# A change to a kernel

A Trainium2 kernel in raw Bass. Each change is traced through the code before it is run; then its result is given, and at the end why.

## The inputs

From the reference program:

~~~python
D_MODEL = 1024
BATCH = 1
SEQ = 512
DEPTH = 2
RW_HEADS = 8
RW_HEAD_DIM = 64
RW_WIDTH = RW_HEADS * RW_HEAD_DIM
RW_DECAY_RANK = 64
RW_ICLR_RANK = 64
RW_GATE_RANK = 128
RW_COLS = 3 * RW_WIDTH + RW_DECAY_RANK + RW_ICLR_RANK + RW_GATE_RANK
RW_GN_EPS = 64e-5
RET_HEADS = 4
RET_QK_DIM = 64
RET_V_DIM = 128
RET_QK_WIDTH = RET_HEADS * RET_QK_DIM
RET_V_WIDTH = RET_HEADS * RET_V_DIM
RET_COLS = 2 * RET_QK_WIDTH + 2 * RET_V_WIDTH
RET_CHUNK = 128
ROPE_BASE = 10000.0
SG_GROUPS = 4
SG_CHUNK = 128
SG_WIDTH = 512
SG_GROUP_DIM = SG_WIDTH // SG_GROUPS
SG_COLS = 2 * SG_WIDTH
N_BRANCH = 3
BRANCH_WIDTH = 512
GATE_COLS = N_BRANCH * D_MODEL
IN_COLS = RW_COLS + RET_COLS + SG_COLS + GATE_COLS
D_FF = 2816
CONV_WIDTH = 3
EPS = 1e-6
DEPTH_2 = 1
MEM_LEN = 256
HEAD_DIM = 64
CONV_CH = D_MODEL // 4
ATTN_HEADS = (3 * D_MODEL // 4) // HEAD_DIM
ATTN_WIDTH = ATTN_HEADS * HEAD_DIM
MIX_WIDTH = CONV_CH + ATTN_WIDTH
IN_WIDTH = 2 * CONV_CH + 3 * ATTN_WIDTH
MEM_HEADS = 4
def setup_inputs(seed=0):
    out = dict(first_inputs(seed))
    for name, value in second_inputs(seed + 1).items():
        if name != "x":
            out[name + "_2"] = value
    return out
def setup_inputs(seed=0):
    import zlib
    import numpy as np
    out = dict(_drawn_inputs(seed))
    spreads = {}
    factors = {'rw_w_up': 8.0,
     'rw_a0': 2.961,
     'rw_k_k': 3.79,
     'rw_k_a': 2.928,
     'rw_lnx_g': 2.936,
     'sg_ln_g': 3.261,
     'sg_ln_b': 5.347,
     'conv_ln_g_2': 3.464,
     'conv_ln_b_2': 4.935,
     'conv_out_g_2': 4.209,
     'xattn_norm_g_2': 8.0,
     'mem_norm_g_2': 8.0,
     'b_group_2': 26.408,
     'b_router_2': 58.08,
     'final_norm_g_2': 7.918,
     'moe_norm_g_2': 8.0}
    for name, (base, spread) in spreads.items():
        noise = np.random.default_rng([zlib.crc32(name.encode()), seed]).standard_normal(out[name].shape)
        drawn = base * np.exp(spread * noise) if base else spread * noise
        out[name] = __import__('jax').numpy.asarray(drawn.astype(out[name].dtype))
    for name, factor in factors.items():
        out[name] = (out[name] * factor).astype(out[name].dtype)
    return out
~~~

## The kernel

This version passes the check below. Parts that the changes do not touch are left out, as marked.

~~~python
from contextlib import ExitStack
import numpy as np
import concourse.bass as bass
from concourse import mybir
F32 = mybir.dt.float32
F32R = mybir.dt.float32r
ALU = mybir.AluOpType
ACT = mybir.ActivationFunctionType
AX = mybir.AxisListType
P = 128
D = 1024
S = 512
# ... lines 13 to 15 left out
RW_T = 14
PAIRS = RW_W // P
C = 64
# ... lines 19 to 23 left out
DECAY = float(np.exp(-0.5))
RET_HEADS = 4
SG_GROUPS = 4
# ... lines 27 to 40 left out
LCOLS = {}
_n = 0
for _name, _k in (("mu", 14), ("w0", 4), ("a0", 4), ("k_k", 4), ("k_a", 4), ("r_k", 4),
                  ("lnx_g", 4), ("lnx_b", 4), ("norm2_g", 8)):
    LCOLS[_name] = (_n, _n + _k)
# ... lines 46 to 70 left out
def next_cols(T, sync, which):
    sync.dma_start(T.lc[:, :], pick(T.dram["layer_cols"], which)).then_inc(T.sems["next"]["cols"], 16)
# ... lines 73 to 83 left out
def rsqrt(act, sem, before, out, sums, scale, eps):
    act.activation(out, sums, ACT.Ln, bias=eps, scale=scale).then_inc(sem, 1)
    act.wait_ge(sem, before + 1)
    act.activation(out, out, ACT.Exp, scale=-0.5).then_inc(sem, 1)
FRONT_CHUNKS = 17
FRONT_SEMS = ("w_full*2 w_hi w_lo done half took*2 clock mean_ready "
              "ret_loaded masks_loaded rotated swapped*4 scored decayed summed squared sq_summed rooted ret_done "
# ... lines 91 to 97 stand in the diff
        def at(home, skip, name, *shape, dt=F32):
            return over(nc, home + skip * 1024, "front_" + name, *shape, dt=dt)
        y_sg, y_rw, p, alpha, runs, beta, bonus, spare = homes
        self.early_hi = at(p, 0, "early_hi", KD, S, dt=F32R)
        early_lo = at(p, 16, "early_lo_a", 4, S, dt=F32R), at(y_sg, 0, "early_lo_b", 4, S, dt=F32R)
        scaled = at(runs, 0, "scaled_a", 4, S), at(beta, 0, "scaled_b", 4, S)
        self.early_lo = lambda k: early_lo[k // 4][:, k % 4, :]
        self.scaled = lambda k: scaled[k // 4][:, k % 4, :]
        self.r = at(spare, 16, "r", S)
        self.qk, self.g = at(alpha, 0, "qk", 4, S), at(runs, 0, "g", 4, S)
        self.vt, self.decay = at(spare, 0, "vt", 4, S), at(y_rw, 0, "decay", RET_HEADS, S)
        self.cossin, self.ret_tmp = at(spare, 8, "cossin", 2, S), at(spare, 12, "ret_tmp", 2, S)
        self.sc, self.rstd = at(spare, 16, "sc", 4, S), at(spare, 24, "rstd", S)
        self.swapped = at(spare, 18, "swapped", 4, S)
# ... lines 112 to 117 stand in the diff
        self.sq, self.rk = at(spare, 18, "sq", 2, S), over(nc, T.w_home + (12 + KD) * 256 * 4, "front_rk", 2, S)
FRONT_ORDER = (0, 1, 2, 3, 4, 5, 6, 9, 10, 11, 12, 13, 14, 15, 16, 7, 8)
TOKEN_CHUNKS = (2, 3, 7, 8)
RW_FIRST, U_FIRST = 18, 30
def token_chunk(c):
    return c in TOKEN_CHUNKS
def front_tile(n):
    return n if n < RW_FIRST else (4, 0, 5, 1, 6, 2, 7, 3, 8, 9, 10, 11)[n - RW_FIRST]
def front_phase(nc, T, f, stale, weights, layer, R, homes, y_ret, y_sg):
    p, nxt = R.p, T.sems["next"]
    jobs, half = 2 * FRONT_CHUNKS, KD // 2
    col = lambda name, j: T.lc[:, LCOLS[name][0] + j:LCOLS[name][0] + j + 1]
    B = FrontWork(nc, T, homes)
    qk, vt, g, u, v = B.qk, B.vt, B.g, y_sg, B.v
    def h_parts(n):
        if Z_JOBS <= n < EARLY_JOBS:
            return (lambda k: B.early_hi[:, k, :]), B.early_lo
        return (lambda k: T.h_hi[:, k, :]), (lambda k: T.h_lo[:, k, :])
    with ExitStack() as ctx:
        def part(name, *shape, dt=F32):
            return ctx.enter_context(nc.sbuf_tensor(f"front_{name}", [P, *shape], dt))
# ... lines 139 to 144 stand in the diff
            if token_chunk(c):
                return T.w[:, s, t * half * 256:(t + 1) * half * 256].rearrange("p (k c) -> p k c", k=half)
            return T.w[:, s, 0:KD * 256].rearrange("p (k c) -> p k c", k=KD)[:, :, t * P:t * P + P]
        def split(w, c, t):
# ... lines 149 to 154 left out
        def _(sync):
# ... lines 156 to 158 left out
            sync.dma_start(R.masks[:, :, :], T.dram["rmask"]).then_inc(f["masks_loaded"], 16)
# ... lines 160 to 165 left out
            for c in range(2, FRONT_CHUNKS):
                sync.wait_ge(f["w_lo"], 2 * (c - 2) + 2)
                sync.dma_start(T.w[:, c % 2, 0:KD * 256], weights(FRONT_ORDER[c])).then_inc(f["w_full"][c % 2], 16)
                if c in (2, 3):
                    for t in range(2):
                        sync.wait_ge(f["took"][t], c - 1)
                        swap_halves(sync, B.swapped[:, 2 * (c - 2) + t, :], qk[:, 2 * (c - 2) + t, :],
                                    f["swapped"][2 * (c - 2) + t])
                if c == 10:
                    sync.wait_ge(f["ret_done"], RET_HEADS)
                    sync.dma_start(B.up[:, :], R.up()[:, 0, :]).then_inc(f["prep_loaded"], 16)
# ... lines 177 to 181 left out
        def _(pool):
# ... lines 183 to 192 left out
            def grow(j):
                pool.wait_ge(f["run_ready"], 2 * j + 2)
                pool.wait_ge(f["rk_ready"], j + 1)
                nc.gpsimd.tensor_tensor(p[:, 4 + j, :], p[:, 4 + j, :], B.w[:, j, :], ALU.mult)
                nc.gpsimd.tensor_tensor(by_chunk(p[:, j, :]), by_chunk(p[:, j, :]), R.runs[:, j, :, 1:C + 1],
                                        ALU.mult).then_inc(f["grown"], 1)
            nc.gpsimd.memset(mean128[:, :], 1.0 / P).then_inc(f["mean_ready"], 1)
            for n in range(jobs):
                low(n)
                if n in (21, 22, 23, 24):
# ... lines 203 to 208 stand in the diff
                c, t = n // 2, n % 2
                pe.wait_ge(f["w_hi"], n + 1)
                hi, lo = split(w_hi, c, t), split(w_lo, c, t)
                h_hi, h_lo = h_parts(n)
                if n == Z_JOBS:
                    pe.wait_ge(f["early_hi"], KD)
                    pe.wait_ge(f["early_lo"], KD)
                for m in range(4):
                    bank = T.ps[m // 2][:, (m % 2) * 256:(m % 2) * 256 + 256]
                    if t == 0 and m % 2 == 0:
                        pe.wait_ge(f["took"][m // 2], c)
# ... lines 220 to 229 left out
            def feature_job(n):
                c, t = n // 2, n % 2
                pe.wait_ge(f["took"][t], c)
                pe.wait_ge(f["w_hi"], n + 1)
                h_hi, h_lo = h_parts(n)
                if n == EARLY_JOBS:
                    pe.wait_ge(f["copied_hi"], KD)
                    pe.wait_ge(f["copied_lo"], KD)
# ... lines 238 to 253 left out
            def values(h):
                if h == 0:
                    for t in range(2):
                        pe.wait_ge(f["took"][t], 4)
# ... lines 258 to 270 left out
            def mix(group):
                if group == 0:
                    pe.wait_ge(f["w_masked"], 1)
                    pe.wait_ge(f["normed"], 4)
                for m in range(4):
                    mm = nc.tensor.matmul(T.ps[2 + group][:, m * P:m * P + P], v[:, m, group * P:group * P + P],
                                          B.wsT[:, group * P:group * P + P], start=True, stop=True)
                mm.then_inc(f["mixed"], 1)
            def decay_and_rate(j):
# ... lines 280 to 284 left out
                else:
                    pe.wait_ge(f["decay_ready"], j)
                    pe.wait_ge(f["rate_ready"], j)
# ... lines 288 to 291 left out
            def sum_kk(j):
                if j:
                    pe.wait_ge(f["guarded"], j)
                else:
                    pe.wait_ge(f["decay_ready"], PAIRS)
                    pe.wait_ge(f["rate_ready"], PAIRS)
                pe.wait_ge(f["kk_squared"], j + 1)
                nc.tensor.matmul(T.ps[6][:, :], T.head_ones[:, :], B.sq[:, j % 2, :], start=True, stop=True).then_inc(
                    f["kk_summed"], 1)
            def sum_rk(j):
                if j:
                    pe.wait_ge(f["rk_taken"], j)
                pe.wait_ge(f["rk_ready"], j + 1)
# ... lines 305 to 327 left out
        def _(act):
            def high(n):
# ... lines 330 to 334 left out
                nc.scalar.copy(split(w_hi, c, t), raw(c, t)).then_inc(f["w_hi"], 1)
            def high_h(ks):
                for k in ks:
                    act.wait_ge(f["h_scaled"], k + 1)
                    nc.scalar.copy(B.early_hi[:, k, :], B.scaled(k)).then_inc(f["early_hi"], 1)
            def keep_high_h(ks):
                act.wait_ge(f["done"], Z_JOBS)
                for k in ks:
                    act.wait_ge(f["early_hi"], k + 1)
                    nc.scalar.copy(T.h_hi[:, k, :], B.early_hi[:, k, :].bitcast(F32)).then_inc(f["copied_hi"], 1)
            def take_tokens(n, b):
# ... lines 346 to 353 left out
                return nc.scalar.copy(out, bank)
            def take(n):
                c, bank = n // 2, T.ps[n % 2][:, :]
                if c < 2:
                    return nc.scalar.copy(qk[:, n, :], bank)
                if c < 6:
# ... lines 360 to 366 stand in the diff
            def root(h):
                act.wait_ge(f["sq_summed"], h + 1)
                if h:
                    act.wait_ge(f["ret_done"], h)
                rsqrt(act, f["rooted"], 2 * h, B.rstd[:, :], T.ps[7][:, :], 1.0, T.eps(EPS))
            def low_rank():
                act.wait_ge(f["shifted"], 2)
# ... lines 374 to 376 left out
            def decay_and_rate(j):
                act.wait_ge(f["decay_summed"], j + 1)
                nc.scalar.activation(B.w[:, j, :], T.ps[6][:, :], ACT.Sigmoid, bias=col("w0", j)).then_inc(
                    f["decay_ready"], 1)
                act.wait_ge(f["rate_summed"], j + 1)
                nc.scalar.activation(B.a[:, j, :], T.ps[7][:, :], ACT.Sigmoid, bias=col("a0", j)).then_inc(
                    f["rate_ready"], 1)
            def grow(j):
                act.wait_ge(f["scanned"], j + 1)
                nc.scalar.activation(R.runs[:, j, :, 1:C + 1], by_chunk(B.w[:, j, :]), ACT.Exp,
                                     scale=-DECAY).then_inc(f["run_ready"], 1)
                nc.scalar.activation(B.w[:, j, :], B.w[:, j, :], ACT.Exp, scale=DECAY).then_inc(f["run_ready"], 1)
# ... lines 389 to 392 left out
            def root_kk(j):
                act.wait_ge(f["guarded"], j + 1)
                norm = B.norm[:, j % 2, :]
                nc.scalar.activation(norm, norm, ACT.Ln, scale=2.0 ** 17).then_inc(f["kk_rooted"], 1)
                act.wait_ge(f["kk_rooted"], 2 * j + 1)
                nc.scalar.activation(norm, norm, ACT.Exp, scale=-0.5, bias=T.half_17ln2[:, :]).then_inc(
                    f["kk_rooted"], 1)
            def take_rk(j):
                if j == 0:
                    act.wait_ge(f["mixed"], SG_GROUPS)
                act.wait_ge(f["rk_summed"], j + 1)
                nc.scalar.copy(R.bonus[:, j, :], T.ps[7][:, :]).then_inc(f["rk_taken"], 1)
            high(0)
            high(1)
            rsqrt(act, f["r_rooted"], 0, B.r[:, :], T.ps[6][:, :], 1.0 / D, T.eps(EPS))
            for n in range(jobs):
                c, t = n // 2, n % 2
                if n == 8:
                    act.wait_ge(f["early_lo"], KD)
                if token_chunk(c) and t == 1:
                    act.wait_ge(f["half"], TOKEN_CHUNKS.index(c) + 1)
                    take_tokens(n, 0).then_inc(f["took"][0], 1)
# ... lines 415 to 417 left out
                if token_chunk(c):
                    if t == 1:
                        take_tokens(n, 1).then_inc(f["took"][1], 1)
                else:
                    take(n).then_inc(f["took"][t], 1)
# ... lines 423 to 432 left out
                if n == 18:
                    root_tokens()
                if n in (19, 20, 21, 22):
                    decay_and_rate(n - 19)
# ... lines 437 to 442 stand in the diff
                    take_rk((n - 25) // 2)
        @block.vector
        def _(dve):
            link = Chain(dve, f["clock"])
            def rotate(t):
# ... lines 448 to 451 left out
                dve.sem_inc(f["rotated"], 1)
# ... lines 453 to 460 left out
            def head_out(h):
                dve.wait_ge(f["rooted"], 2 * h + 2)
                link(nc.vector.tensor_tensor(B.ret_tmp[:, 0, :], T.ps[6][:, :], B.rstd[:, :], ALU.mult))
                dve.wait_ge(f["took"][h % 2], 5 + h // 2)
                nc.vector.tensor_tensor(y_ret[:, h, :], B.ret_tmp[:, 0, :], g[:, h, :], ALU.mult).then_inc(
                    f["ret_done"], 1)
            def shift(t, n, d):
                dve.wait_ge(f["took"][n % 2], n // 2 + 1)
                nc.vector.tensor_tensor(d[:, 1:S], p[:, t, 0:S - 1], p[:, t, 1:S], ALU.subtract)
                link(nc.vector.tensor_scalar(d[:, 0:1], p[:, t, 0:1], -1.0, None, ALU.mult))
                nc.vector.scalar_tensor_tensor(out=p[:, t, :], in0=d, scalar=col("mu", t), in1=p[:, t, :],
# ... lines 472 to 477 stand in the diff
                link(nc.vector.bn_stats(stats[:, m, :], v[:, m, :]))
                nc.vector.bn_aggr(mv[:, m, :], stats[:, m, :]).then_inc(f["stats"], 1)
            def centre(m):
                dve.wait_ge(f["sg_rooted"], 2)
                nc.vector.tensor_scalar(v[:, m, :], v[:, m, :], mv[:, m, 0:1], sg_rstd[:, m:m + 1], ALU.subtract,
                                        ALU.mult).then_inc(f["centred"], 1)
            def mix_tmp(group):
# ... lines 485 to 493 stand in the diff
                nc.vector.tensor_tensor(y_sg[:, group, :], mix_tmp(group), u[:, group, :], ALU.mult)
            def scan(j):
                dve.wait_ge(f["decay_ready"], j + 1)
# ... lines 497 to 514 stand in the diff
                                               op0=ALU.mult, op1=ALU.mult).then_inc(f["rk_ready"], 1)
            def guard(j):
                dve.wait_ge(f["kk_summed"], j + 1)
# ... lines 518 to 532 stand in the diff
                dve.wait_ge(f["r_rooted"], 2)
                for k in range(KD):
                    nc.vector.scalar_tensor_tensor(out=B.scaled(k), in0=T.xT[:, k, :], scalar=T.ng[:, k:k + 1],
                                                   in1=B.r[:, :], op0=ALU.mult, op1=ALU.mult).then_inc(
                                                       f["h_scaled"], 1)
            def scale_tables():
                dve.wait_ge(f["ret_loaded"], 32)
                for e in range(2):
                    nc.vector.tensor_tensor(B.cossin[:, e, :], B.cossin[:, e, :], B.r[:, :], ALU.mult).then_inc(
                        f["tables_scaled"], 1)
                dve.wait_ge(f["tables_scaled"], 2)
            def low_h():
                for k in range(KD):
                    dve.wait_ge(f["early_hi"], k + 1)
                    nc.vector.tensor_tensor(B.early_lo(k), B.scaled(k), B.early_hi[:, k, :].bitcast(F32),
                                            ALU.subtract).then_inc(f["early_lo"], 1)
            def keep_low_h():
                dve.wait_ge(f["done"], Z_JOBS)
                dve.wait_ge(f["early_lo"], KD)
                for k in range(KD):
                    nc.vector.tensor_copy(T.h_lo[:, k, :], B.early_lo(k).bitcast(F32)).then_inc(f["copied_lo"], 1)
            shifts = []
            scale_h()
# ... lines 556 to 563 stand in the diff
            for t in range(4):
                rotate(t)
            for h in range(RET_HEADS):
                decays(h)
                if h == 3:
                    shift(12, 12, B.sg_tmp[:, 0, :])
                    shift(13, 13, B.sg_tmp[:, 1, :])
                head_out(h)
            dve.wait_ge(f["ret_done"], RET_HEADS)
            link(nc.vector.memset(R.runs[:, :, :, 0:1], 1.0))
# ... lines 574 to 577 left out
                centre(m)
            scan(0)
            keys(0)
            scan(1)
# ... lines 582 to 606 stand in the diff
    def sb(kb, name, *shape):
        return over(nc, home + kb * 1024, "rec_" + name, *shape)
    def own_buffers(X, units):
        X.LT, X.X, X.XT, X.T1, X.BT0, X.BT1 = (units(n) for n in "LT X XT T1 BT0 BT1".split())
# ... lines 611 to 613 left out
    spare = iter(range(12))
    weights = T.w.rearrange("p s c -> p (s c)")
    def in_weights(_):
        i = next(spare)
# ... lines 618 to 621 left out
    rmask = R.masks
# ... lines 623 to 629 left out
    for c in range(NCH // 4):
        with nc.Block() as block:
# ... lines 632 to 639 left out
            def _(act):
                for s, B in enumerate(sets):
                    for n, t in enumerate((B.bT, B.kT, B.vT)):
                        act.wait_ge(pre[s]["turned"], n + 1)
                        nc.scalar.copy(flat(t[:, :, :]), T.ps[4 * s + n][:, :]).then_inc(
                            pre[s]["turned_taken"], 1)
                for lev in range(LEVELS):
                    for s, B in enumerate(sets):
                        act.wait_ge(pre[s]["t1_done"], lev + 1)
                        nc.scalar.copy(flat(B.T1[:, :, :]), T.ps[4 * s + 3][:, :]).then_inc(
# ... lines 650 to 695 left out
            def _(pe):
                for s, B in enumerate(sets):
# ... lines 698 to 700 left out
                    beta, kappa, alpha, rho = (of_tokens(t) for t in (R.beta, R.kappa, R.alpha, R.rho))
                    value = of_tokens(R.p[:, 8:12, :])
# ... lines 703 to 708 left out
                    product(3, beta, alpha)
                    for bank, src in enumerate((beta, kappa, value)):
# ... lines 711 to 716 left out
                    product(1, kappa, alpha)
                    pe.wait_ge(pre[s]["turned_taken"], 3)
                    product(2, beta, rho)
# ... lines 720 to 743 left out
        with nc.Block() as block:
# ... lines 745 to 749 left out
            def _(pe):
                for n, B, first, bank in steps:
# ... lines 752 to 759 left out
                    own = lambda t: (lambda q, j: t[q, first + j, :])
# ... lines 761 to 767 left out
                    add(right, tokens(R.alpha), shared_by_chunks(M), False, True).then_inc(rec["right_done"], 1)
# ... lines 769 to 771 left out
                    add(y, shared_by_chunks(M), tokens(R.rho), True, False)
# ... lines 773 to 777 left out
            def _(act):
                for n, B, first, bank in steps:
                    right, u, change, y = T.ps[bank:bank + 4]
                    act.wait_ge(rec["right_done"], n + 1)
                    nc.scalar.copy(flat(Rs[:, :, :]), right[:, 0:PAIRS * C]).then_inc(rec["right_taken"], 1)
# ... lines 783 to 785 left out
                    nc.scalar.copy(R.y[:, :, chunk_tokens(4 * c + n)], y[:, 0:PAIRS * C].rearrange(
                        "p (j t) -> p j t", j=PAIRS)).then_inc(rec["y_taken"], 1)
            @block.vector
            def _(dve):
                for n, B, first, bank in steps:
# ... lines 791 to 796 left out
                    nc.vector.tensor_tensor(M[:, :, :], M[:, :, :],
                                            R.runs[:, :, 4 * c + n, C:C + 1].to_broadcast([P, PAIRS, C]),
# ... lines 799 to 804 left out
BACK_ORDER = (1, 2, 0)
# ... lines 806 to 817 left out
def back_fetch(T, sems, layer):
    def fetch(sync, c):
        s, full = c % 2, sems["w_full"][c % 2]
        if c < 12:
            part = pick(T.dram["w_merge"], layer, 4 * BACK_ORDER[c // 4] + c % 4)
            sync.dma_start(T.merge_first[:, :] if c == 0 else T.w[:, s, 0:12 * 256], part).then_inc(full, 16)
# ... lines 824 to 834 left out
class BackWork:
    def __init__(self, nc, home):
        def at(skip, name, *shape, dt=F32):
            return over(nc, home + int(skip * 1024), "back_" + name, *shape, dt=dt)
        self.y_hi, self.y_lo = at(24, "y_hi", 12, S, dt=F32R), at(0, "y_lo", 12, S, dt=F32R)
        self.merged, self.m_lo = at(52, "merged", KD, S), at(52, "m_lo", KD, S, dt=F32R)
        self.sq, self.up, self.rstd = at(70, "sq", PAIRS, S), at(86, "up", RW_W), at(124, "rstd", PAIRS, S)
# ... lines 842 to 847 left out
def back_phase(nc, T, f, stale, layer, R, y_ret, y_sg, home, gain):
    B = BackWork(nc, home)
# ... lines 850 to 852 left out
    col = lambda name, j: T.lc[:, LCOLS[name][0] + j:LCOLS[name][0] + j + 1]
    fetch = back_fetch(T, f, layer)
    nxt = T.sems["next"]
    y_rw = R.y
    y = [part[:, k, :] for part in (y_ret, y_sg, y_rw) for k in range(4)]
# ... lines 858 to 879 left out
    with nc.Block() as block:
        @block.sync
        def _(sync):
            clear(sync, stale)
            clear(sync, nxt)
            sync.dma_start(B.up[:, :], R.up()[:, 1, :]).then_inc(f["loaded"], 16)
# ... lines 886 to 912 left out
        def _(pe):
# ... lines 914 to 940 left out
            def variances():
                for j in range(PAIRS):
                    pe.wait_ge(f["squared"], j + 1)
                    nc.tensor.matmul(T.ps[4 + j][:, :], T.head_ones[:, :], B.sq[:, j, :], start=True,
                                     stop=True).then_inc(f["var_done"], 1)
            def out_gates():
                pe.wait_ge(f["loaded"], 16)
                pe.wait_ge(f["rooted"], PAIRS)
                for j in range(PAIRS):
                    nc.tensor.matmul(T.ps[4 + j][:, :], B.up[:, j * P:j * P + P], R.p[:, 13, :], start=True,
                                     stop=True).then_inc(f["gate_done"], 1)
            def sum_squares(x, first):
                nc.tensor.matmul(T.ps[6][:, :], T.ones[:, :], x, start=first, stop=not first).then_inc(f["x_summed"], 1)
# ... lines 954 to 1039 left out
        def _(act):
            def high(n):
                if n < BACK_JOBS:
                    c = back_chunk(n)
                    act.wait_ge(f["w_full"][c % 2], back_loaded(c))
                    nc.scalar.copy(split(B.w_hi, n), raw(n)).then_inc(f["w_hi"], 1)
            def high_y(tiles):
                for k in range(tiles.start, tiles.stop):
                    nc.scalar.copy(B.y_hi[:, k, :], y[k]).then_inc(f["y_hi"], 1)
            def squares():
                for j in range(PAIRS):
                    act.wait_ge(f["centred"], j + 1)
                    nc.scalar.activation(B.sq[:, j, :], y_rw[:, j, :], ACT.Square).then_inc(f["squared"], 1)
            def roots():
                for j in range(PAIRS):
                    act.wait_ge(f["var_done"], j + 1)
                    nc.scalar.activation(B.rstd[:, j, :], T.ps[4 + j][:, :], ACT.Ln, bias=T.eps(GN_EPS),
                                         scale=1.0 / 64).then_inc(f["rooted"], 1)
                for j in range(PAIRS):
                    act.wait_ge(f["rooted"], j + 1)
                    nc.scalar.activation(B.rstd[:, j, :], B.rstd[:, j, :], ACT.Exp, scale=-0.5).then_inc(f["rooted"], 1)
            def high_m(m):
                act.wait_ge(f["added"], 16 + m + 1)
                nc.scalar.copy(B.m_hi[:, m, :], B.merged[:, m, :]).then_inc(f["m_hi"], 1)
            def square_x(m, n):
# ... lines 1065 to 1069 left out
                nc.scalar.activation(B.x_sq[:, m % 2, :], xT[:, m, :], ACT.Square).then_inc(f["x_squared"], 1)
            def high_u(m):
                act.wait_ge(f["x_added"], m + 1)
                nc.scalar.activation(h_hi[:, m, :], xT[:, m, :], ACT.Identity, scale=gain[:, m:m + 1]).then_inc(
# ... lines 1074 to 1105 left out
            for j in range(FT):
                s = j % 2
                for t in range(2):
# ... lines 1109 to 1113 left out
                    nc.scalar.activation(B.conv[:, 2 * s + t, :], B.un[:, 2 * s + t, :], ACT.Identity,
                                         bias=B.taps[:, j, 4 * t + 3:4 * t + 4],
                                         scale=B.taps[:, j, 4 * t + 2:4 * t + 3]).then_inc(
# ... lines 1117 to 1119 left out
            for m in range(KD):
# ... lines 1121 to 1126 left out
                nc.scalar.activation(h_hi[:, m, :], xT[:, m, :], ACT.Identity, scale=T.ng[:, m:m + 1]).then_inc(
# ... lines 1128 to 1130 left out
        def _(dve):
# ... lines 1132 to 1172 left out
            def add_square(m, n):
                dve.wait_ge(f["x_squared"], n + 1)
                first = B.x_sq[:, 0, :] if m == 1 else B.sq_sum
                if m > 1:
                    dve.wait_ge(f["sq_added"], m - 1 + (KD - 2) * (n > m))
                nc.vector.tensor_tensor(B.sq_sum, first, B.x_sq[:, m % 2, :], ALU.add).then_inc(f["sq_added"], 1)
# ... lines 1179 to 1240 left out
def swap_halves(sync, out, x, sem):
    for first in range(0, P, 32):
        other = first ^ 32
        sync.dma_start(out[first:first + 32], x[other:other + 32]).then_inc(sem, 16)
# ... lines 1245 to 1256 left out
    T = Named()
    T.dram = dram
    T.xT = sb("xT", KD, S)
    T.hT_home = next_home(nc)
    T.hT = sb("hT", KD, S)
    T.w_home = next_home(nc)
    T.w = sb("w", 2, 12 * 256)
    T.ident, T.head_ones, T.ones = sb("ident", P), sb("head_ones", P), sb("ones", P)
    T.lc, T.scalars, T.g2 = sb("layer_cols", NLCOL), sb("scalars", 4), sb("gains2", NGCOL)
    T.ng = sb("next_gain", KD)
    T.eps = lambda e: T.scalars[:, (EPS, GN_EPS, LN_EPS).index(e):][:, 0:1]
    T.half_17ln2 = T.scalars[:, 3:4]
    T.ps = [ctx.enter_context(nc.psum_tensor(f"bank{i}", [P, 512], F32)) for i in range(8)]
# ... lines 1270 to 1273 left out
    T.h_hi = over(nc, T.hT_home, "h_hi", KD, S, dt=F32R)
    T.h_lo = ctx.enter_context(nc.sbuf_tensor(f"h_lo_{nc.next_id()}", [P, KD, S], F32R))
    T.ng2 = over(nc, next_home(nc) + 133 * 1024, "next_gains", 2 * KD)
# ... lines 1277 to 1280 left out
def start_phase(nc, T, sems):
    with nc.sbuf_tensor([P, KD, S], F32) as sq, nc.Block() as block:
# ... lines 1283 to 1296 left out
        def _(pool):
            nc.gpsimd.memset(T.ones[:, :], 1.0).then_inc(sems["ones_ready"], 1)
            for k in range(1, KD, 2):
                pool.wait_ge(sems["x_full"][k], 16)
                nc.gpsimd.tensor_tensor(sq[:, k, :], T.xT[:, k, :], T.xT[:, k, :], ALU.mult).then_inc(
                    sems["squared_pool"], 1)
        @block.scalar
        def _(act):
            act.wait_ge(sems["gains_made"], 1)
            for k in range(KD):
                act.wait_ge(sems["x_full"][k], 16)
                nc.scalar.activation(T.h_hi[:, k, :], T.xT[:, k, :], ACT.Identity, scale=T.ng[:, k:k + 1]).then_inc(
                    sems["z_hi"], 1)
                if k % 2 == 0:
                    nc.scalar.activation(sq[:, k, :], T.xT[:, k, :], ACT.Square).then_inc(sems["squared_act"], 1)
# ... lines 1312 to 1330 left out
def layers(nc, ctx, T):
# ... lines 1332 to 1339 left out
    with nc.Fori(0, DEPTH) as layer:
        gain = lambda name: T.lc[:, LCOLS[name][0]:LCOLS[name][1]]
        w_in = lambda c: pick(d["w_in"], layer, c)
        with ExitStack() as rw:
# ... lines 1344 to 1347 left out
            y_ret, y_sg, y_rw = (keep(n, 4, S) for n in ("y_ret", "y_sg", "y_rw"))
            R = Named()
# ... lines 1350 to 1359 left out
            with nc.sbuf_tensor("front_spare", [P, 28 * 256], F32):
                front_phase(nc, T, front, stale, w_in, layer, R, (*homes[1:8], rest), y_ret, y_sg)
            rwkv_chunk_phases(nc, T, pre, rec, R, homes[0], lambda sync: back_fetch(T, back, layer)(sync, 0))
            with nc.sbuf_tensor("back_rest", [P, 47 * 256], F32):
                back_phase(nc, T, back, rec, layer, R, y_ret, y_sg, homes[0], gain("norm2_g"))
    T.after_layers = back
# ... lines 1366 to 1389 left out
        def at(skip, name, *shape, dt=F32):
            return over(nc, home + int(skip * 1024), "mid_" + name, *shape, dt=dt)
# ... lines 1392 to 1400 left out
        self.r, self.r1, self.sq = at(127, "r", S), at(129, "r1", S), at(131, "sq", S)
# ... lines 1402 to 1416 left out
        def at(skip, name, *shape, dt=F32):
            return over(nc, home + int(skip * 1024), "moe_" + name, *shape, dt=dt)
# ... lines 1419 to 1424 left out
        self.xg, self.sq, self.sq_sum = at(112, "xg", 2, S), at(116, "sq", 2, S), at(120, "sq_sum", S)
# ... lines 1426 to 1428 left out
        self.wr, self.bias, self.iota = then("wr", KD, G + E), then("bias", G + E), then("iota", E)
        self.before, self.slots = then("before", P), then("slots", SLOTS)
# ... lines 1431 to 1453 left out
def mid_phase(nc, T, f, stale, home, M, moe):
    B = MidWork(nc, T, home)
# ... lines 1456 to 1487 left out
    with nc.Block() as block:
        @block.sync
        def _(sync):
# ... lines 1491 to 1498 left out
            for c in range(2, MID_CHUNKS):
                sync.wait_ge(f["w_lo"], 2 * (c - 2) + 2)
                fetch(c)
                for n in (2 * c - 4, 2 * c - 3):
                    if n in TURNED:
                        i = TURNED.index(n)
                        sync.wait_ge(f["took"][n % 2], n // 2 + 1)
# ... lines 1506 to 1521 left out
        def _(pool):
# ... lines 1523 to 1526 left out
            def add_tile(k):
                pool.wait_ge(f["sq_ready"], k + 1)
                if k == 0:
                    nc.gpsimd.tensor_copy(M.sq_sum[:, :], M.sq[:, 0, :]).then_inc(f["sq_added"], 1)
                else:
                    pool.wait_ge(f["sq_added"], k)
                    nc.gpsimd.tensor_tensor(M.sq_sum[:, :], M.sq_sum[:, :], M.sq[:, k % 2, :], ALU.add).then_inc(
# ... lines 1534 to 1539 left out
            def add_squares(g):
                pool.wait_ge(f["a_squared"], g + 1)
                nc.gpsimd.tensor_tensor(B.a_sum[:, :], B.a_sum[:, :], B.sq[:, :], ALU.add).then_inc(f["a_added"], 1)
# ... lines 1543 to 1554 left out
        def _(pe):
            def columns(n, bank, hi, lo, ks, start, stop):
                first, last = ks[0], ks[-1]
# ... lines 1558 to 1565 left out
            def feature_job(n, hi, lo, width=S, hook=None, late_hook=None):
                c, t = n // 2, n % 2
                bank = T.ps[t][:, 0:width]
                pe.wait_ge(f["took"][t], c)
# ... lines 1570 to 1590 left out
            def tokens_job(n, tiles, hi_of, lo_of):
# ... lines 1592 to 1594 left out
                for m in range(tiles):
                    b, o = (m // 2, m % 2) if tiles == 4 else (m, 0)
                    bank = T.ps[b][:, o * 256:o * 256 + 256]
                    if t == 0 and o == 0:
                        pe.wait_ge(f["took"][b], c)
# ... lines 1600 to 1608 left out
            def out_job(n):
                t = n % 2
                hi, lo = (lambda k: T.h_hi[:, k, :]), (lambda k: T.h_lo[:, k, :])
                pe.wait_ge(f["took"][t], n // 2)
# ... lines 1613 to 1621 left out
                columns(n, T.ps[2 + t][:, :], hi, lo, range(2), True, True).then_inc(f["done"], 1)
# ... lines 1623 to 1671 left out
            def values(g):
# ... lines 1673 to 1679 left out
                for b in range(2):
                    pe.wait_ge(f["took"][b], V_JOBS[g // 2] // 2 + 1)
# ... lines 1682 to 1717 left out
            def cross_scores(h):
                first = 2 + 2 * (h % 2)
                pe.wait_ge(f["took"][1], CROSS // 2 + h + 1)
                pe.wait_ge(f["took"][0], CROSS // 2 + h + 1)
# ... lines 1722 to 1811 left out
            def out_part(n, ks):
                c, t = n // 2, n % 2
                if ks[0] == 0:
                    pe.wait_ge(f["took"][t], c)
# ... lines 1816 to 1861 left out
            def turn_root():
                pe.wait_ge(f["r_rooted"], 2)
                pe.wait_ge(f["took"][0], MID_CHUNKS)
# ... lines 1865 to 1868 left out
            def rank():
                pe.wait_ge(f["chosen_ready"], 1)
                pe.wait_ge(f["took"][1], MID_CHUNKS)
# ... lines 1872 to 1897 left out
        def _(act):
# ... lines 1899 to 1908 left out
            def take(n):
# ... lines 1910 to 1915 left out
                elif n in V_JOBS:
# ... lines 1917 to 1919 left out
                    for m in range(4):
                        ins = nc.scalar.activation(B.v[:, m, 256 * x:256 * x + 256],
                                                   T.ps[m // 2][:, (m % 2) * 256:(m % 2) * 256 + 256], ACT.Identity,
                                                   scale=B.r_col[:, m:m + 1])
                        if m % 2:
                            ins.then_inc(f["took"][m // 2], 1)
                elif MEM_V <= n < OUT_2 and t == 1:
                    x = (n - MEM_V) // 2
                    for m in range(2):
                        nc.scalar.activation(B.mem_v[:, m, 256 * x:256 * x + 256], T.ps[m][:, 0:256], ACT.Identity,
                                             scale=B.rm_col[:, m:m + 1]).then_inc(f["took"][m], 1)
# ... lines 1931 to 1937 left out
            def split_mem():
                act.wait_ge(f["mem_loaded"], 16)
                for k in range(KD):
                    nc.scalar.activation(B.mem_hi[:, k, :], B.mem[:, k, :], ACT.Identity,
                                         scale=gain("mem_norm_g_2", k)).then_inc(f["mem_hi"], 1)
# ... lines 1943 to 1955 left out
            def put(g):
# ... lines 1957 to 1959 left out
                else:
                    nc.scalar.activation(T.h_hi[:, 2 + g, :], T.ps[6][:, :], ACT.Identity,
                                         scale=gain("attn_out_g_2", g)).then_inc(f["a_hi"], 1)
# ... lines 1963 to 1966 left out
            def early_a():
                for g in range(3):
                    nc.scalar.activation(T.h_hi[:, 2 + g, :], B.a[:, g, :], ACT.Identity,
                                         scale=gain("attn_out_g_2", g)).then_inc(f["a_hi"], 1)
# ... lines 1971 to 1984 left out
            def weigh_tile(k):
                act.wait_ge(f["took"][k % 2], (CROSS_OUT + k) // 2 + 1)
                if k < last:
# ... lines 1988 to 1990 left out
                    nc.scalar.activation(M.xg[:, k % 2, :], xT[:, k, :], ACT.Identity,
                                         scale=gain("moe_norm_g_2", k)).then_inc(f["xg_ready"], 1)
# ... lines 1993 to 1995 left out
            def high_tile(k):
                act.wait_ge(f["tile_turned"], k + 1)
                nc.scalar.copy(M.tile(M.h_hi, k), T.ps[2 + k % 3][:, :].rearrange("p (m c) -> p m c", m=4)).then_inc(
# ... lines 1999 to 2003 left out
            for n in range(MID_JOBS):
# ... lines 2005 to 2063 left out
                if OUT_2 <= n < CROSS:
                    k = n - OUT_2
                    act.wait_ge(f["x_added"], k + 1)
                    nc.scalar.activation(B.zx_hi[:, k, :], xT[:, k, :], ACT.Identity,
                                         scale=gain("xattn_norm_g_2", k)).then_inc(f["zx_hi"], 1)
# ... lines 2069 to 2098 left out
            rsqrt(nc.scalar, f["r_rooted"], 0, M.r_row[0:1, :], T.ps[5][0:1, :], 1.0 / D, T.eps(EPS)[0:1, :])
# ... lines 2100 to 2258 left out
                dve.sem_inc(f["took"][t], 1)
# ... lines 2260 to 2425 left out
def experts_phase(nc, T, sems, stale, M, quads, first_quad, first=False):
# ... lines 2427 to 2431 left out
    with nc.Block() as block:
# ... lines 2433 to 2438 left out
        def in_loop(eng, n, first=0):
# ... lines 2440 to 2610 left out
        def _(act):
# ... lines 2612 to 2617 left out
            def silu(g, s, b):
                act.wait_ge(sems["up_done"], g + 2)
                nc.scalar.activation(sil[:, :], up_banks[0][:, :], ACT.Silu,
                                     scale=slot_gate[:, s, 2 * b + 1:2 * b + 2]).then_inc(sems["silu_done"], 1)
# ... lines 2622 to 2631 left out
            for q, s, more in quads_and_more(act):
                for b in range(2):
# ... lines 2634 to 2642 left out
                    for half in range(2):
# ... lines 2644 to 2646 left out
                        nc.scalar.activation(y_hi[:, 512 * half:512 * half + 512], y_banks[half][:, :], ACT.Identity,
                                             scale=slot_gate[:, s, 2 * b:2 * b + 1]).then_inc(sems["y_hi"], 1)
# ... lines 2649 to 2788 left out
        T = shared(nc, ctx, dram)
        T.sems = shared_sems(nc, ctx)
# ... lines 2791 to 2803 left out
def shape_constants():
    f4 = np.float32
    s = np.arange(P)
    head, tok, col = s // C, (s % C)[:, None], np.arange(C)[None, :]
# ... lines 2808 to 2833 left out
def layout(a):
# ... lines 2835 to 2849 left out
    first = np.arange(RW_T, RW_T + 20)
# ... lines 2851 to 2895 left out
def kernel(**inputs):
# ... lines 2897 to 2900 left out
    dram = {name[3:]: nc.dram_tensor(name, a.shape, mybir.dt.from_np(a.dtype), kind="ExternalInput").ap()
# ... lines 2902 to 2906 left out
~~~

## The check

Each version is built for the chip and then run in the instruction-level simulator with its race detector on. The run must end, and the outputs must be finite and agree with the reference within bounds. A version can fail by a data race, a semaphore race, a deadlock, NaN or inf, wrong values, a read of memory that it has not written, or a refusal by the build. The simulator fills memory that was never written with NaN and refuses most reads of bytes that still belong to an earlier tile.

## Change 1, to the kernel above

~~~diff
--- before.py
+++ after.py
@@ -91,7 +91,7 @@
               "sg_loaded w_masked stats sg_shifted sg_rooted normed mixed centred scaled "
               "prep_loaded shifted low_ready decay_summed rate_summed decay_ready rate_ready scanned run_ready grown "
               "kk_squared kk_summed guarded kk_rooted rk_ready rk_summed rk_taken "
-              "r_rooted h_scaled tables_scaled early_hi early_lo copied_hi copied_lo")
+              "r_rooted h_scaled tables_scaled early_hi early_lo copied_hi copied_lo blended biased")
 Z_JOBS, EARLY_JOBS = 4, 12
 class FrontWork:
     def __init__(self, nc, T, homes):
@@ -112,6 +112,7 @@
         self.v, self.rows, self.wsT = at(beta, 0, "v", 4, S), at(bonus, 0, "rows", 2, S), at(bonus, 6, "wsT", S)
         self.mix_bias = at(spare, 12, "mix_bias", S)
         self.causal, self.sg_tmp = at(spare, 26, "causal", S), over(nc, T.w_home + KD * 256 * 4, "front_sg_tmp", 2, S)
+        self.blend = at(spare, 26, "blend", S)
         self.w, self.a = at(spare, 0, "w", PAIRS, S), at(y_rw, 0, "a", PAIRS, S)
         self.tmp, self.norm = at(spare, 8, "tmp", 2, S), at(spare, 22, "norm", 2, S)
         self.up, self.chunk_start = at(spare, 14, "up", RW_W), at(spare, 16, "chunk_start", S)
@@ -139,6 +140,7 @@
         w_hi, w_lo = part("w_hi", 2, KD, P, dt=F32R), part("w_lo", 2, KD, P, dt=F32R)
         stats, mv, sg_rstd = part("stats", 4, 6), part("mv", 4, 2), part("sg_rstd", 4)
         one_less_ka, mean128 = part("one_less_ka", 4), part("mean128", P)
+        one_less_mu = part("one_less_mu", 12)
         block = ctx.enter_context(nc.Block())
         def raw(c, t):
             s = c % 2
@@ -203,6 +205,11 @@
                     scale_tokens(n - 21)
                 if n in (26, 28, 30, 32):
                     grow((n - 26) // 2)
+            for group in range(2):
+                n = U_FIRST + group
+                pool.wait_ge(f["took"][n % 2], n // 2 + 1)
+                pool.wait_ge(f["biased"], group + 1)
+                nc.gpsimd.tensor_tensor(y_sg[:, group, :], B.sg_tmp[:, group, :], u[:, group, :], ALU.mult)
         @block.tensor
         def _(pe):
             def tokens_job(n):
@@ -360,7 +367,24 @@
                     return nc.scalar.activation(g[:, n - 8, :], bank, ACT.Silu)
                 if n >= U_FIRST:
                     return nc.scalar.activation(u[:, n - U_FIRST, :], bank, ACT.Gelu)
-                return nc.scalar.copy(p[:, front_tile(n), :], bank)
+                t = front_tile(n)
+                if n < RW_FIRST:
+                    return nc.scalar.copy(p[:, t, :], bank)
+                act.wait_ge(f["shifted"], max(2, n - RW_FIRST + 1))
+                nc.scalar.activation(p[:, t, :], bank, ACT.Identity, scale=one_less_mu[:, t:t + 1])
+                return nc.scalar.copy(B.tmp[:, n % 2, :], bank)
+            def blend(j):
+                act.wait_ge(f["shifted"], 2 * j + 3)
+                k = p[:, 4 + j, :]
+                nc.scalar.activation(R.alpha[:, j, :], k, ACT.Identity, scale=col("k_k", j))
+                if j >= 2:
+                    act.wait_ge(f["kk_summed"], j - 1)
+                nc.scalar.activation(B.sq[:, j % 2, :], k, ACT.Square, scale=col("k_k", j)).then_inc(
+                    f["kk_squared"], 1)
+                if j:
+                    act.wait_ge(f["rk_ready"], j)
+                nc.scalar.activation(B.blend[:, :], B.a[:, j, :], ACT.Identity, scale=col("k_a", j),
+                                     bias=one_less_ka[:, j:j + 1]).then_inc(f["blended"], 1)
             def square(h):
                 act.wait_ge(f["summed"], h + 1)
                 nc.scalar.activation(B.ret_tmp[:, 1, :], T.ps[6][:, :], ACT.Square).then_inc(f["squared"], 1)
@@ -437,6 +461,8 @@
                 if n in (22, 23):
                     grow(2 * (n - 22))
                     grow(2 * (n - 22) + 1)
+                if n in (19, 21, 23, 25):
+                    blend((n - 19) // 2)
                 if n in (24, 26, 28, 30):
                     root_kk((n - 24) // 2)
                 if n in (25, 27, 29, 31):
@@ -472,6 +498,12 @@
                                                op0=ALU.mult, op1=ALU.add).then_inc(f["shifted"], 1)
                 shifts.append(t)
                 dve.wait_ge(f["shifted"], len(shifts))
+            def shift_taken(n):
+                t = front_tile(n)
+                dve.wait_ge(f["took"][n % 2], n // 2 + 1)
+                nc.vector.scalar_tensor_tensor(out=p[:, t, 1:S], in0=B.tmp[:, n % 2, 0:S - 1], scalar=col("mu", t),
+                                               in1=p[:, t, 1:S], op0=ALU.mult, op1=ALU.add).then_inc(f["shifted"], 1)
+                shifts.append(t)
             def measure(m):
                 if m % 2 == 0:
                     dve.wait_ge(f["took"][m // 2], TOKEN_CHUNKS[3] + 1)
@@ -485,9 +517,12 @@
                 return (B.sg_tmp, B.tmp)[group // 2][:, group % 2, :]
             def bias_group(group):
                 dve.wait_ge(f["mixed"], group + 1)
+                if group == 2:
+                    dve.wait_ge(f["shifted"], len(shifts))
                 bias = B.mix_bias[:, group * P:group * P + P].unsqueeze(1).to_broadcast([P, 4, P])
                 link(nc.vector.tensor_tensor(mix_tmp(group).rearrange("p (m i) -> p m i", m=4),
                                              T.ps[2 + group][:, :].rearrange("p (m i) -> p m i", m=4), bias, ALU.add))
+                dve.sem_inc(f["biased"], 1)
             def gate_group(group):
                 n = U_FIRST + group
                 dve.wait_ge(f["took"][n % 2], n // 2 + 1)
@@ -497,18 +532,12 @@
                 nc.vector.tensor_tensor_scan(B.w[:, j, :], B.chunk_start[:, :], B.w[:, j, :], 0.0, ALU.mult,
                                              ALU.add).then_inc(f["scanned"], 1)
             def keys(j):
-                shift(4 + j, RW_FIRST + 2 * j, B.tmp[:, 0, :])
-                shift(j, RW_FIRST + 1 + 2 * j, B.tmp[:, 1, :])
-                r, k, kk = p[:, j, :], p[:, 4 + j, :], R.alpha[:, j, :]
-                link(nc.vector.tensor_scalar(kk, k, col("k_k", j), None, ALU.mult))
-                if j >= 2:
-                    dve.wait_ge(f["kk_summed"], j - 1)
-                nc.vector.tensor_tensor(B.sq[:, j % 2, :], kk, kk, ALU.mult).then_inc(f["kk_squared"], 1)
-                dve.wait_ge(f["rate_ready"], j + 1)
-                d = B.tmp[:, 0, :]
-                link(nc.vector.tensor_scalar(d, B.a[:, j, :], col("k_a", j), one_less_ka[:, j:j + 1], ALU.mult,
-                                             ALU.add))
-                link(nc.vector.tensor_tensor(k, k, d, ALU.mult))
+                shift_taken(RW_FIRST + 2 * j)
+                shift_taken(RW_FIRST + 1 + 2 * j)
+                r, k = p[:, j, :], p[:, 4 + j, :]
+                dve.wait_ge(f["blended"], j + 1)
+                dve.wait_ge(f["shifted"], len(shifts))
+                link(nc.vector.tensor_tensor(k, k, B.blend[:, :], ALU.mult))
                 if j >= 2:
                     dve.wait_ge(f["rk_summed"], j - 1)
                 nc.vector.scalar_tensor_tensor(out=B.rk[:, j % 2, :], in0=r, scalar=col("r_k", j), in1=k,
@@ -518,15 +547,16 @@
                 nc.vector.tensor_scalar(B.norm[:, j % 2, :], T.ps[6][:, :], 1e-24, None, ALU.max).then_inc(
                     f["guarded"], 1)
             def betas(j):
-                kk, d = R.alpha[:, j, :], B.tmp[:, 0, :]
+                kk, beta = R.alpha[:, j, :], R.beta[:, j, :]
                 dve.wait_ge(f["kk_rooted"], 2 * j + 2)
                 link(nc.vector.tensor_tensor(kk, kk, B.norm[:, j % 2, :], ALU.mult))
-                link(nc.vector.tensor_tensor(d, kk, B.a[:, j, :], ALU.mult))
+                link(nc.vector.tensor_tensor(beta, kk, B.a[:, j, :], ALU.mult))
                 dve.wait_ge(f["run_ready"], 2 * j + 2)
-                nc.vector.tensor_tensor(R.beta[:, j, :], d, B.w[:, j, :], ALU.mult)
+                nc.vector.tensor_tensor(beta, beta, B.w[:, j, :], ALU.mult)
                 link(nc.vector.tensor_tensor(by_chunk(kk), by_chunk(kk), R.runs[:, j, :, 0:C], ALU.mult))
             def bonus(j):
-                shift(8 + j, RW_FIRST + 8 + j, B.tmp[:, 1, :])
+                shift_taken(RW_FIRST + 8 + j)
+                dve.wait_ge(f["shifted"], len(shifts))
                 dve.wait_ge(f["rk_taken"], j + 1)
                 link(nc.vector.tensor_tensor(R.bonus[:, j, :], R.bonus[:, j, :], p[:, 8 + j, :], ALU.mult))
             def scale_h():
@@ -556,8 +586,9 @@
             low_h()
             scale_tables()
             dve.wait_ge(nxt["cols"], 16)
-            link(nc.vector.tensor_scalar(one_less_ka[:, :], T.lc[:, LCOLS["k_a"][0]:LCOLS["k_a"][1]], -1.0, 1.0,
-                                         ALU.mult, ALU.add))
+            for out, first, count in ((one_less_ka, "k_a", 4), (one_less_mu, "mu", 12)):
+                columns = T.lc[:, LCOLS[first][0]:LCOLS[first][0] + count]
+                link(nc.vector.tensor_scalar(out[:, :], columns, -1.0, 1.0, ALU.mult, ALU.add))
             dve.wait_ge(f["sg_loaded"], 48)
             nc.vector.tensor_tensor(B.wsT[:, :], B.wsT[:, :], B.causal[:, :], ALU.mult).then_inc(f["w_masked"], 1)
             keep_low_h()
@@ -582,25 +613,27 @@
             scan(2)
             keys(1)
             scan(3)
+            keys(2)
             guard(0)
-            keys(2)
+            keys(3)
+            guard(1)
             dve.wait_ge(f["mixed"], SG_GROUPS)
             betas(0)
-            guard(1)
-            keys(3)
+            bias_group(0)
+            bias_group(1)
+            bonus(0)
             betas(1)
+            bonus(1)
             guard(2)
-            bonus(0)
             betas(2)
+            bonus(2)
             guard(3)
-            bonus(1)
-            bonus(2)
             betas(3)
             bonus(3)
-            for group in range(SG_GROUPS):
-                bias_group(group)
-            for group in range(SG_GROUPS):
-                gate_group(group)
+            bias_group(2)
+            bias_group(3)
+            gate_group(2)
+            gate_group(3)
 def rwkv_chunk_phases(nc, T, pre, rec, R, home, fetch_first):
     U = 2 * PAIRS
     heads = (slice(0, C), slice(C, 2 * C))
~~~

### Trace

1. Hunks in order.
 - Semaphores `blended`, `biased` join the list.
 - `B.blend` is placed at spare 26 KiB, over `causal`.
 - `one_less_mu` is a new [P, 12] buffer.
 - Pool gains a tail gating groups 0 and 1 from `sg_tmp` into `y_sg`.
 - ACT `take` for jobs 18 to 29 now writes `p[:, t]` scaled by 1-mu and raw data into `B.tmp[:, n % 2]`; a new `blend(j)` writes `R.alpha`, `B.sq`, `B.blend`, incrementing `kk_squared` and `blended`.
 - The ACT loop calls `blend` at n = 19, 21, 23, 25.
 - DVE gains `shift_taken`; `bias_group` gains a wait and an increment.
 - `keys` loses its alpha, square and blend operations along with its `rate_ready` wait; `betas` works in `R.beta`; `bonus` uses `shift_taken`.
 - `one_less_mu` is filled, and the DVE tail is reordered.

2. Arithmetic of the new shift. The old form is p + mu*(prev - p), with -p standing for the difference in column 0. The new form is (1-mu)*p everywhere, plus mu*prev in columns 1 to S-1. These agree. `one_less_mu` covers mu columns 0 to 11, and tiles of jobs 18 to 29 are 0 to 11. DVE fills it before its first `shift`, and ACT waits `max(2, n - RW_FIRST + 1)` on `shifted`, at least 2. Its contents are ready.

3. Reuse of `B.tmp[:, n % 2]`. Shifts 12 and 13 make `shifted` 2, and `shift_taken(n)` makes it n - 15. Job 20 overwrites job 18's half and waits 3, which is `shift_taken(18)`. Job 24 waits 7, `shift_taken(22)`; job 29 waits 12, `shift_taken(27)`. DVE calls run 18, 19, ... 29 in order. Jobs 18 and 19 overwrite `cossin` bytes; shifted 2 follows the rotations in DVE order. `bias_group(2)` writes `tmp` after `bonus(3)` and waits `shifted` for all of them. This reuse is sound.

4. Does `shift_taken` read finished data? It waits `took[n % 2] >= n // 2 + 1`, incremented by the raw copy, which ACT issues after the scaled write in its strict FIFO. Column 0 of `p` is covered likewise, and so is the later ACT read through `shifted >= 2j+3`.

5. Bytes under `blend`. Spare 26 to 28 KiB fits the 28 KiB spare. `causal` is last read by the DVE multiply that sets `w_masked`, which precedes shift 12 in DVE order; `blend(0)` waits `shifted >= 3`. `norm` ends at 26 KiB. Reuse over j: `blend(j)` waits `rk_ready >= j`, and that follows the DVE multiply reading `B.blend`. `R.alpha` overlies `qk`; shifted 3 follows `ret_done` 4, hence the scores. No overlap remains open.

6. Inputs of `blend(j)`: `k` through `shifted`; `one_less_ka` through early DVE work; and `B.a[:, j, :]`, written by ACT itself in `decay_and_rate(j)` with `.then_inc(f["rate_ready"], 1)`. The removed DVE line was `dve.wait_ge(f["rate_ready"], j + 1)`, and `blend` holds no wait on `rate_ready`. The question is whether another wait on ACT proves that write complete.

7. Does same-engine order suffice? The Trainium skill says ScalarE's queue is strict FIFO, and its VectorE page says AWS's compiler treats a same-engine read-after-write as needing a semaphore, with a ScalarE accumulator result read stale by the next op as a measured case. The kernel itself puts waits between dependent ACT operations: `act.wait_ge(sem, before + 1)` in `rsqrt`, `act.wait_ge(f["kk_rooted"], 2 * j + 1)` in `root_kk`, and `act.wait_ge(f["early_hi"], k + 1)` in `keep_high_h`. FIFO issue is no completion.

8. Trip j = 0, n = 19. ACT executes `take(19)`, then `decay_and_rate(0)`: the sigmoid into `B.w[:, 0]` makes `decay_ready` 1, then the sigmoid into `B.a[:, 0]` makes `rate_ready` 1. The line numbers show only the `if n in (22, 23)` block before `blend(0)`, and it is skipped. `blend(0)` waits `shifted >= 3`. That increment is `shift_taken(18)`, whose DVE predecessors waited `decay_ready >= 1` (in `scan(0)`) and `took[0] >= 10` (job 18). Both increments come before the `B.a` write on ACT, so neither implies it finished. `kk_summed` and `rk_ready` waits are skipped for j = 0. The alpha and Square activations follow, then `B.blend` is computed from `B.a[:, 0, :]`. Nothing in this chain waits on `rate_ready` 1 or on anything after it, so the write and the read are unordered.

9. Trip j = 1, n = 21. `decay_and_rate(2)` runs just before and waits `decay_summed >= 3`; PE's `decay_and_rate(2)` first waits `rate_ready >= 2`, so `B.a[:, 1]` is proved complete. At n = 23, `B.a[:, 2]` is covered by `decay_and_rate(3)` at n = 22. At n = 25, j = 3: `kk_summed >= 2` comes from PE's `sum_kk`, whose j = 0 call waits `rate_ready >= PAIRS`. Only j = 0 is exposed, because it runs before the second `decay_and_rate`.

10. Deadlock check. `scan(0)` needs `decay_ready` 1, given before `blend(0)`, so DVE reaches `shift_taken(18)`. `take(28)` needs `shifted` 11, from `bonus(0)`'s `shift_taken(26)`, which DVE reaches after `betas(0)` has `kk_rooted` 2 (n = 24). `root_kk(2)` at n = 28 needs `guard(2)`, after `bonus(1)`, which needs `rk_taken` 2 from n = 27. The PE loop placing `sum_kk` and `sum_rk` is left out, but no printed lines form a cycle.

11. Pool tail. It waits `took` for jobs 30 and 31 and `biased` 1 and 2; `dve.sem_inc` follows a `link`. Its operands are SBUF, legal for Pool. `bias_group(0)` writes `sg_tmp` after shifts 12 and 13 used it. `betas` writes `R.beta` over `v` after `mixed` reaches 4. `betas` reads `B.a` behind `kk_rooted`, a later ACT increment. All are ordered.

12. Weighing. Space growth is 48 bytes, and no wrong formula was found. The single fault is the ACT read of `B.a[:, 0, :]` in `blend(0)` with no wait proving ACT's own write finished, the protection having gone with the old `rate_ready` wait. It occurs on every schedule, at n = 19. Two activations between the write and the read might hide it in time, but they do not order it. The forecast is a data race reported on `B.a`.

Verdict before the run: it fails with a data race (chance of passing: 13 in 100).

### Result

The version failed with a data race.

~~~text
RaceCondition: Single-core race (core 0)
READ(front_a_232_233) without proper synchronization with prior op WRITE(front_a_232_233) which is Activation instruction #92, but this READ is only synchronized with Activation instructions through #91.
Prior Instruction I-1975 : ACT Activation wait:S[front_rate_summed]>=1 out=[dt.float32@front_a_232_233_set:[[2048, 128], [1, 512]]] in=[dt.float32@bank7_set:[[512, 128], [1, 512]], dt.float32@layer_cols_set+18:[[50, 128], [1, 1]], 1, 0] func=ActivationFunctionType.Sigmoid  update:S[front_rate_ready]++1
Current Instruction I-1979 : ACT Activation out=[dt.float32@front_blend_228_229_set:[[512, 128], [1, 512]]] in=[dt.float32@front_a_232_233_set:[[2048, 128], [1, 512]], dt.float32@front_one_less_ka_set:[[4, 128], [1, 1]], dt.float32@layer_cols_set+26:[[50, 128], [1, 1]], 0] func=ActivationFunctionType.Identity  update:S[front_blended]++1
~~~

## Trying a fix

Steps 6 and 8 found this fault. READ I-1979 writes `front_blend` from `front_a`; WRITE I-1975, Activation #92, increments `rate_ready`, and the read is ordered only through #91. `blend(0)` must itself wait for that increment; its successors are covered, by step 9.

~~~diff
--- before.py
+++ after.py
@@ -384,4 +384,5 @@
                 if j:
                     act.wait_ge(f["rk_ready"], j)
+                act.wait_ge(f["rate_ready"], j + 1)
                 nc.scalar.activation(B.blend[:, :], B.a[:, j, :], ACT.Identity, scale=col("k_a", j),
                                      bias=one_less_ka[:, j:j + 1]).then_inc(f["blended"], 1)
~~~

The sigmoid's own increment proves `B.a[:, j, :]` written before `B.blend` reads it. ACT issued that sigmoid earlier, so the wait cannot close a cycle, and later `rate_ready` increments follow the wait on the same engine. The remaining risk is a hidden second fault: `keys(3)` now precedes `guard(1)` and needs `rk_summed` 2, and the PE loop that places `sum_kk` and `sum_rk` is left out. An alternating order there is likely, and it would run. Chance of passing: 82 in 100.

The patched version passed the check.

The run confirms that the added wait orders the read of `B.a`, and that the reordered DVE and Pool work completes; the patched version was not run on a chip. The patch cures the fault and gives up only the chance to read before the sigmoid completes. The forecast's "later `rate_ready` increments follow the wait" fails for j = 1 and 2: increment 3 precedes the wait of j = 1 and increment 4 that of j = 2, safely, each being ordered after the counted ones. Its alternating `sum_kk` and `sum_rk` order was a guess.

## Why change 1 failed

The rule comes from the message: program order on ACT alone does not order a read after the completion of an earlier write. Before the change the reader was DVE, and `keys` held the wait on `rate_ready`. Whether a chip would read stale bytes is open: two activations stand between the pair, the Trainium skill's VectorE page measured stale reads only for consecutive operations, and no chip run is shown.

The trace in hindsight. Steps 6 to 8 decided it. The recounts in steps 3, 9 and 10 hold: job 24 waits 7, `take(28)` waits 11, and `kk_summed` 2 covers j = 3. Step 5's claim that `R.alpha` overlies `qk` and step 11's that `R.beta` overlies `v` rest on left-out lines, as does the placement of `sum_kk` and `sum_rk` that step 10 leaves open. The patched version, which differs only by the new wait, settles the doubts over deadlock, reuse of `B.tmp`, the Pool tail and values, in the simulator alone.

To carry over. When a consumer moves onto the engine that produces its operand, check that the wait on the producer's completion moves with it or that another wait proves the same, and trace the first trip, where waits guarded by `if j` are skipped and later trips' indirect cover is absent.
